# Regenerated PE, ACT and DVE step orders for the dense phase, matched to the present slab list (Bv at slabs 22-25, Cv at 34-37)

A Trainium2 kernel in raw Bass, reviewed for correctness before it was run.

## The reference

~~~python
import jax, jax.numpy as jnp
from jax import lax
import numpy as np
D_MODEL = 1024
BATCH = 1
SEQ = 256
DEPTH = 2
CHUNK = 64
QBLK = 128
EPS = 1e-6
A_HEADS = 8
A_HEAD_DIM = 64
A_WIDTH = A_HEADS * A_HEAD_DIM
A_DECAY_LORA = 64
A_AAA_LORA = 64
A_GATE_LORA = 128
A_GN_EPS = 64e-5
A_DECAY_SCALE = 0.6065306597126334
A_SHIFT_COLS = 3 * A_WIDTH + A_DECAY_LORA + A_AAA_LORA + A_GATE_LORA
A_SPLIT_POINTS = (A_WIDTH, 2 * A_WIDTH, 3 * A_WIDTH, 3 * A_WIDTH + A_DECAY_LORA,
                  3 * A_WIDTH + A_DECAY_LORA + A_AAA_LORA)
B_HEADS = 8
B_HEAD_DIM = 64
B_WIDTH = B_HEADS * B_HEAD_DIM
C_HEADS = 4
C_QK_DIM = 64
C_V_DIM = 2 * C_QK_DIM
C_QK_COLS = C_HEADS * 2 * C_QK_DIM
C_WIDTH = C_HEADS * C_V_DIM
ROPE_THETA = 500000.0
C_ROT_DIMS = C_QK_DIM // 4
N_BRANCHES = 3
D_FF = 2816
CONV_WIDTH = 3
GROUP_POINTS = (A_SHIFT_COLS,
                A_SHIFT_COLS + 3 * B_WIDTH,
                A_SHIFT_COLS + 3 * B_WIDTH + 2 * C_QK_COLS + C_WIDTH)
IN_COLS = GROUP_POINTS[2] + N_BRANCHES * D_MODEL
kernel_name = "hybrid_rwkv7_stickbreak_diffattn_convffn"
def rms_norm(x, g):
    xf = x.astype(jnp.float32)
    y = xf * lax.rsqrt(jnp.mean(xf * xf, axis=-1, keepdims=True) + EPS)
    return (y * g.astype(jnp.float32)).astype(x.dtype)
def causal_shift(z, n):
    return jnp.pad(z, ((0, 0), (n, 0), (0, 0)))[:, :z.shape[1]]
def sweep_query_blocks(block_fn, q_list, kv_list):
    t_len = q_list[0].shape[2]
    outs = []
    for lo in range(0, t_len, QBLK):
        hi = lo + QBLK
        outs.append(block_fn(lo, *[q[:, :, lo:hi] for q in q_list],
                             *[z[:, :, :hi] for z in kv_list]))
    return jnp.concatenate(outs, axis=2)
def partial_rope(x, cos, sin):
    half = C_ROT_DIMS // 2
    x1, x2, xp = x[..., :half], x[..., half:C_ROT_DIMS], x[..., C_ROT_DIMS:]
    return jnp.concatenate([x1 * cos - x2 * sin, x1 * sin + x2 * cos, xp], axis=-1)
def rwkv7_time_mix(pa, mu, w0, w_up, a0, a_up, g_up, k_k, k_a, r_k, ln_w, ln_b):
    f32 = jnp.float32
    bsz, t_len, _ = pa.shape
    pa = pa + (causal_shift(pa, 1) - pa) * mu
    r, k, v, dw, da, dg = jnp.split(pa, A_SPLIT_POINTS, axis=-1)
    decay = jnp.exp(-A_DECAY_SCALE * jax.nn.sigmoid((w0 + jnp.tanh(dw) @ w_up).astype(f32)))
    a = jax.nn.sigmoid(a0 + da @ a_up)
    g = jax.nn.sigmoid(dg) @ g_up
    kk = k * k_k
    k = k * (1 + (a - 1) * k_a)
    heads = lambda z: z.reshape(bsz, t_len, A_HEADS, A_HEAD_DIM).astype(f32)
    r, k, v, a, kk, decay = heads(r), heads(k), heads(v), heads(a), heads(kk), heads(decay)
    kk = kk * lax.rsqrt(jnp.maximum(jnp.sum(kk * kk, axis=-1, keepdims=True), 1e-24))
    def step(S, inp):
        r_t, w_t, k_t, v_t, kk_t, a_t = inp
        sa = jnp.einsum('bhvk,bhk->bhv', S, -kk_t)
        S = (S * w_t[:, :, None, :] + sa[..., None] * (kk_t * a_t)[:, :, None, :]
             + v_t[..., None] * k_t[:, :, None, :])
        return S, jnp.einsum('bhvk,bhk->bhv', S, r_t)
    xs = tuple(jnp.swapaxes(z, 0, 1) for z in (r, decay, k, v, kk, a))
    S0 = jnp.zeros((bsz, A_HEADS, A_HEAD_DIM, A_HEAD_DIM), f32)
    _, o = lax.scan(step, S0, xs)
    o = jnp.swapaxes(o, 0, 1)
    mean = jnp.mean(o, axis=-1, keepdims=True)
    var = jnp.mean(jnp.square(o - mean), axis=-1, keepdims=True)
    o = ((o - mean) * lax.rsqrt(var + A_GN_EPS)).reshape(bsz, t_len, A_WIDTH)
    o = o * ln_w.astype(f32) + ln_b.astype(f32)
    bonus = jnp.sum(r * k * r_k.astype(f32), axis=-1, keepdims=True) * v
    o = o + bonus.reshape(bsz, t_len, A_WIDTH)
    return o.astype(pa.dtype) * g
def stick_breaking_attention(pb):
    f32 = jnp.float32
    bsz, t_len, _ = pb.shape
    q, k, v = (z.reshape(bsz, t_len, B_HEADS, B_HEAD_DIM).transpose(0, 2, 1, 3)
               for z in jnp.split(pb, 3, axis=-1))
    scale = B_HEAD_DIM ** -0.5
    def block(lo, qb, kb, vb):
        z = jnp.einsum('bhqd,bhkd->bhqk', qb, kb).astype(f32) * scale
        t = lo + jnp.arange(qb.shape[2])[:, None]
        s = jnp.arange(kb.shape[2])[None, :]
        mask = s < t
        log_skip = jnp.where(mask, jax.nn.log_sigmoid(-z), 0.0)
        later = lax.cumsum(log_skip, axis=3, reverse=True) - log_skip
        A = jnp.where(mask, jnp.exp(jax.nn.log_sigmoid(z) + later), 0.0)
        return jnp.einsum('bhqk,bhkd->bhqd', A.astype(vb.dtype), vb)
    o = sweep_query_blocks(block, (q,), (k, v))
    return o.transpose(0, 2, 1, 3).reshape(bsz, t_len, B_WIDTH)
def differential_attention(pc, lam_vecs, subln_g, lambda_init, cos, sin):
    f32 = jnp.float32
    bsz, t_len, _ = pc.shape
    q, k, v = jnp.split(pc, (C_QK_COLS, 2 * C_QK_COLS), axis=-1)
    qk_heads = lambda z: z.reshape(bsz, t_len, C_HEADS, 2, C_QK_DIM).transpose(3, 0, 2, 1, 4)
    q = partial_rope(qk_heads(q), cos, sin)
    k = partial_rope(qk_heads(k), cos, sin)
    v = v.reshape(bsz, t_len, C_HEADS, C_V_DIM).transpose(0, 2, 1, 3)
    lv = lam_vecs.astype(f32)
    lam = jnp.exp(jnp.sum(lv[0] * lv[1])) - jnp.exp(jnp.sum(lv[2] * lv[3])) + lambda_init
    scale = C_QK_DIM ** -0.5
    def block(lo, q1b, q2b, k1b, k2b, vb):
        q_chunk = (lo + jnp.arange(q1b.shape[2])) // CHUNK
        k_chunk = jnp.arange(k1b.shape[2]) // CHUNK
        mask = k_chunk[None, :] <= q_chunk[:, None]
        def attn_map(qb, kb):
            z = jnp.einsum('bhqd,bhkd->bhqk', qb, kb).astype(f32) * scale
            return jax.nn.softmax(jnp.where(mask, z, -jnp.inf), axis=-1)
        A = attn_map(q1b, k1b) - lam * attn_map(q2b, k2b)
        return jnp.einsum('bhqk,bhkd->bhqd', A.astype(vb.dtype), vb)
    o = sweep_query_blocks(block, (q[0], q[1]), (k[0], k[1], v))
    o = rms_norm(o, subln_g) * (1.0 - lambda_init)
    return o.transpose(0, 2, 1, 3).reshape(bsz, t_len, C_WIDTH)
def conv_ffn(h, w_up, conv_w, conv_b, w_down):
    u = h @ w_up
    u = conv_b + sum(conv_w[j] * causal_shift(u, CONV_WIDTH - 1 - j) for j in range(CONV_WIDTH))
    gate, val = jnp.split(u, 2, axis=-1)
    return (jax.nn.silu(gate) * val) @ w_down
def setup_inputs(seed: int = 0) -> dict:
    key = jax.random.key(seed)
    ks = iter(jax.random.split(key, 40))
    nrm = lambda shape, scale: scale * jax.random.normal(next(ks), shape, jnp.float32)
    L, D = DEPTH, D_MODEL
    return {
        'x': nrm((BATCH, SEQ, D), 1.0),
        'norm_mix_g': 1.0 + nrm((L, D), 0.02),
        'norm_ffn_g': 1.0 + nrm((L, D), 0.02),
        'w_in': nrm((L, D, IN_COLS), D ** -0.5),
        'rwkv_mu': jax.random.uniform(next(ks), (L, A_SHIFT_COLS), jnp.float32),
        'rwkv_w0': nrm((L, A_WIDTH), 0.5),
        'rwkv_w_up': nrm((L, A_DECAY_LORA, A_WIDTH), 0.5 * A_DECAY_LORA ** -0.5),
        'rwkv_a0': nrm((L, A_WIDTH), 0.5),
        'rwkv_a_up': nrm((L, A_AAA_LORA, A_WIDTH), 0.5 * A_AAA_LORA ** -0.5),
        'rwkv_g_up': nrm((L, A_GATE_LORA, A_WIDTH), A_GATE_LORA ** -0.5),
        'rwkv_k_k': 0.85 + nrm((L, A_WIDTH), 0.05),
        'rwkv_k_a': 1.0 + nrm((L, A_WIDTH), 0.05),
        'rwkv_r_k': nrm((L, A_HEADS, A_HEAD_DIM), 0.1),
        'rwkv_ln_w': 1.0 + nrm((L, A_WIDTH), 0.02),
        'rwkv_ln_b': nrm((L, A_WIDTH), 0.02),
        'diff_lambda': nrm((L, 4, C_QK_DIM), 0.1),
        'diff_subln_g': 1.0 + nrm((L, C_V_DIM), 0.02),
        'w_branch_a': nrm((L, A_WIDTH, D), A_WIDTH ** -0.5),
        'w_branch_b': nrm((L, B_WIDTH, D), B_WIDTH ** -0.5),
        'w_branch_c': nrm((L, C_WIDTH, D), C_WIDTH ** -0.5),
        'w_out': nrm((L, D, D), D ** -0.5),
        'ffn_w_up': nrm((L, D, 2 * D_FF), D ** -0.5),
        'ffn_conv_w': nrm((L, CONV_WIDTH, 2 * D_FF), CONV_WIDTH ** -0.5),
        'ffn_conv_b': nrm((L, 2 * D_FF), 0.02),
        'ffn_w_down': nrm((L, D_FF, D), D_FF ** -0.5),
        'norm_final_g': 1.0 + nrm((D,), 0.02),
    }
def reference(x, norm_mix_g, norm_ffn_g, w_in, rwkv_mu, rwkv_w0, rwkv_w_up, rwkv_a0,
              rwkv_a_up, rwkv_g_up, rwkv_k_k, rwkv_k_a, rwkv_r_k, rwkv_ln_w, rwkv_ln_b,
              diff_lambda, diff_subln_g, w_branch_a, w_branch_b, w_branch_c, w_out,
              ffn_w_up, ffn_conv_w, ffn_conv_b, ffn_w_down, norm_final_g):
    t_len = x.shape[1]
    inv_freq = ROPE_THETA ** (-jnp.arange(0, C_ROT_DIMS, 2, dtype=jnp.float32) / C_ROT_DIMS)
    ang = jnp.arange(t_len, dtype=jnp.float32)[:, None] * inv_freq[None, :]
    cos, sin = jnp.cos(ang).astype(x.dtype), jnp.sin(ang).astype(x.dtype)
    for l in range(DEPTH):
        h = rms_norm(x, norm_mix_g[l])
        proj = h @ w_in[l]
        pa, pb, pc, pg = jnp.split(proj, GROUP_POINTS, axis=-1)
        oa = rwkv7_time_mix(pa, rwkv_mu[l], rwkv_w0[l], rwkv_w_up[l], rwkv_a0[l], rwkv_a_up[l],
                            rwkv_g_up[l], rwkv_k_k[l], rwkv_k_a[l], rwkv_r_k[l],
                            rwkv_ln_w[l], rwkv_ln_b[l])
        ob = stick_breaking_attention(pb)
        lambda_init = 0.8 - 0.6 * float(np.exp(-0.3 * l))
        oc = differential_attention(pc, diff_lambda[l], diff_subln_g[l], lambda_init, cos, sin)
        ga, gb, gc = jnp.split(jax.nn.sigmoid(pg), N_BRANCHES, axis=-1)
        merged = ga * (oa @ w_branch_a[l]) + gb * (ob @ w_branch_b[l]) + gc * (oc @ w_branch_c[l])
        x = x + merged @ w_out[l]
        x = x + conv_ffn(rms_norm(x, norm_ffn_g[l]), ffn_w_up[l], ffn_conv_w[l],
                         ffn_conv_b[l], ffn_w_down[l])
    return rms_norm(x, norm_final_g)
_drawn_inputs = setup_inputs
def setup_inputs(seed=0):
    import zlib
    import numpy as np
    out = dict(_drawn_inputs(seed))
    spreads = {}
    factors = {'norm_ffn_g': 2.879,
     'rwkv_k_k': 8.0,
     'rwkv_ln_w': 7.148,
     'rwkv_ln_b': 6.401,
     'diff_lambda': 5.249,
     'diff_subln_g': 4.801,
     'ffn_conv_b': 2.954,
     'norm_final_g': 2.794}
    for name, (base, spread) in spreads.items():
        noise = np.random.default_rng([zlib.crc32(name.encode()), seed]).standard_normal(out[name].shape)
        drawn = base * np.exp(spread * noise) if base else spread * noise
        out[name] = __import__('jax').numpy.asarray(drawn.astype(out[name].dtype))
    for name, factor in factors.items():
        out[name] = (out[name] * factor).astype(out[name].dtype)
    return out
~~~

## The kernel before

This version failed with a data race:

~~~text
RaceCondition: Single-core race (core 0)
WRITE(sb_vb) without proper synchronization with prior op WRITE(sb_vb) which is Activation instruction #99, but this WRITE is only synchronized with Activation instructions through #94.
Prior Instruction I-6845 : ACT Activation wait:S[slab_done]>=24 out=[dt.float32@sb_vb_set:[[1024, 128], [1, 512]]] in=[dt.float32@psum_set:[[4096, 128], [1, 512]], 0, dt.float32@sb_rs_set+256:[[258, 128], [1, 1]], 0] func=ActivationFunctionType.Copy  update:S[emptied_act]++1
Current Instruction I-6848 : ACT Activation wait:S[slab_done]>=25 out=[dt.float32@sb_vb_set:[[1024, 128], [1, 512]]] in=[dt.float32@psum_set:[[4096, 128], [1, 512]], 0, dt.float32@sb_rs_set+256:[[258, 128], [1, 1]], 0] func=ActivationFunctionType.Copy  update:S[emptied_act]++1
~~~

Parts that the change does not touch are left out, as marked.

~~~python
from contextlib import ExitStack
import concourse.bass as bass
from concourse import mybir
F32 = mybir.dt.float32
F32R = mybir.dt.float32r
F16 = mybir.dt.float16
ALU = mybir.AluOpType
ACT = mybir.ActivationFunctionType
AX = mybir.AxisListType
P = 128
T = 256
D = 1024
KT = D // P
C = 128
HD = 64
AH = 8
CH = 4
BW = 512
BT = BW // P
FT = 2816 // P
SLAB = 1024
RING = 4
AHEAD = 3
DECAY_SCALE = 0.6065306597126334
A_SLABS = 14
DENSE = ([("A", j) for j in range(A_SLABS)]
         + [("Bq", c) for c in range(BT)] + [("Bk", c) for c in range(BT)] + [("Bv", i) for i in range(4)]
         + [("Cq", c) for c in range(BT)] + [("Ck", c) for c in range(BT)] + [("Cv", i) for i in range(4)]
         + [("G", g) for g in range(2 * KT)]
         + [s for i in range(4) for s in (("G", 2 * KT + 2 * i), ("BR", 0, i), ("G", 2 * KT + 2 * i + 1))]
         + [("BR", *bc) for bc in ((1, 0), (1, 1), (1, 2), (2, 0), (1, 3), (2, 1), (2, 2), (2, 3))]
         + [("O", c) for c in range(KT)])
FFN0 = len(DENSE)
SLABS = FFN0 + 3 * FT
FU = 4
FTURNS = (FT - 2) // FU
OUTS, OUT_OF = [], {}
for _n, _s in enumerate(DENSE):
    if _s[0] in ("Bv", "Cv"):
        if _s[1] == 0:
            OUT_OF[_n] = [len(OUTS), len(OUTS) + 1]
            OUTS += ["act", "act"]
        else:
            OUT_OF[_n] = OUT_OF[_n - 1]
    else:
        OUT_OF[_n] = [len(OUTS)]
        OUTS.append("dve")
BANK = [0, 1, 2, 5] + [(m - 4) % 3 for m in range(4, len(OUTS) - KT)] + [5, 6, 7, 3] * 2
BEFORE = {m: max(p for p in range(m) if BANK[p] == BANK[m]) for m in range(len(OUTS)) if BANK[m] in BANK[:m]}
EMPTIED = {m: OUTS[:m + 1].count(OUTS[m]) for m in range(len(OUTS))}
WORK = [
    ("xs", 0), ("norm", 0), ("lam",), ("lora",), ("up",), ("upg",), ("kkq",), ("kk",), ("kkn",), ("prepa",),
    ("prepb",), ("rk",), ("bon",), ("blk",), ("sel",), ("natv",), ("sol", 0), ("natk",), ("sol", 1), ("mat", 0,
    "ab"), ("sol", 2), ("mat", 0, "akb"), ("sol", 3), ("mat", 1, "ab"), ("sol", 4), ("mat", 1, "akb"), ("back",),
    ("place", 0), ("m1", 0, 16), ("m1", 1, 16), ("dxy", 0, 16), ("dxy", 1, 16), ("m1", 0, 32), ("m1", 1, 32),
    ("dxy", 0, 32), ("dxy", 1, 32), ("m1", 0, 64), ("m1", 1, 64), ("dxy", 0, 64), ("dxy", 1, 64), ("place", 1),
    ("rhs0", 0), ("rhs0", 1), ("u0", 0), ("u0", 1), ("s1", 0), ("s1", 1), ("rhs1", 0), ("rhs1", 1), ("u1", 0),
    ("u1", 1), ("o", 0), ("o", 1), ("mat", 2, "ab"), ("mat", 2, "akb"), ("mat", 3, "ab"), ("mat", 3, "akb"), ("m1",
    2, 16), ("m1", 3, 16), ("dxy", 2, 16), ("dxy", 3, 16), ("m1", 2, 32), ("m1", 3, 32), ("dxy", 2, 32), ("dxy", 3,
    32), ("m1", 2, 64), ("m1", 3, 64), ("dxy", 2, 64), ("dxy", 3, 64), ("rhs0", 2), ("rhs0", 3), ("u0", 2), ("u0",
    3), ("s1", 2), ("s1", 3), ("rhs1", 2), ("rhs1", 3), ("u1", 2), ("u1", 3), ("o", 2), ("o", 3), ("gn1",), ("bz",
    0), ("gn2",), ("btri", 0), ("bz", 1), ("gn3",), ("rope", 0), ("bav", 0), ("btri", 1), ("bz", 2), ("rope", 1),
    ("gn4",), ("bav", 1), ("bz", 3), ("btri", 2), ("bav", 2), ("btri", 3), ("bav", 3), ("cs", 0, 0), ("gsig", 0),
    ("cs", 0, 1), ("gsig", 1), ("ct", 0), ("cs", 1, 0), ("cs", 1, 1), ("cav", 0), ("ct", 1), ("cs", 2, 0), ("cs", 2,
    1), ("cav", 1), ("ct", 2), ("cs", 3, 0), ("cs", 3, 1), ("cav", 2), ("ct", 3), ("cav", 3), ("crms",), ("gsig",
    2), ("gsig", 3), ("xs", 1)]
def placed(text):
    out, rest = [], list(WORK)
    for word in text.split():
        kind, _, span = word[0], word[0], word[1:]
        if kind == "+":
            for _ in range(int(span or 1)):
                out.append(rest.pop(0))
        else:
            first, _, last = span.partition("-")
            out += [(kind, n) for n in range(int(first), int(last or first) + 1)]
    return out + rest
STEPS = placed(
    "+ D0-2 +2 D3-4 + D5 + D6 + D7-9 + D10 + D11 +3 D12-15 + D16 +5 D17-18 +2 D19 +4 D20 +2 D21 +3 D22-25 +10 D26 "
    "+5 D27 +2 D28 +2 D29 +2 D30 +2 D31 +2 D32 +2 D33 + D34 + D35 +10 D36 +4 D37 +2 D38 +4 D39 +2 D40 +2 D41 +2 "
    "D42 + D43 +2 D44-45 +5 D46 + D47-48 + D49-51 +3 D52-55 +2 D56 +4 D57-59 + D60 +4 D61-63 +4 D64-65 +4 D66-67 "
    "+ D68 + D69 +2 D70-71 + D72-81 + ")
ACT_STEPS = placed(
    "+ D0-2 +2 E0-1 D3 E2 D4 + D5 E3-4 D6 + E5 D7 E6 + D8-9 + E7-8 D10 E9 + E10 D11 E11 + D12 + D13-14 + E12-13 "
    "D15 + E14 +3 D16-17 +2 D18-19 +6 D20 +2 E15 D21 E16 D22 +3 E17-18 D26 D23-25 E23-25 +2 E19 +7 D27 + E20 +4 "
    "D28 +2 E21 +3 E28-29 + D29-31 + E30 +5 E31 +2 D32-34 + D35 E32 +3 E33-34 +5 E35 + D36 +2 D37-38 E36 +11 E40 "
    "D39-40 + E41 + D41 E42-44 +2 D42 E45-46 D43 + D44 + E47 + D45 + D46 E48 + E49 + D47 E50 + E51 + D48 + D49 "
    "E52 D50 E53 D51 E54 + E55 +2 D52 + D53-54 E56-57 + E58 D55-56 +2 D57 + E59-60 +2 D58-59 E61 +3 E62 + D60-62 "
    "E63 D63 +2 E64 + D64 + E65 + D65 E66 +4 E67 D66-67 E68 D68 +2 E69-70 D69-70 E71 + E72 D71-72 E73 + D73 E74 "
    "D74 + D75 E75 D76 E76 D77 E77-78 D78-80 E79-81 D81 + ")
DVE_STEPS = placed(
    "+ D0-1 + D2 E0-3 D3 + E4 D4 + D5-6 + E5-6 + D7 E7 D8 + D9 E8-9 D10 E10 + E11 + D11-12 E12 + E13 D13 E14 +2 "
    "D14 E15 D15 +5 D16 E16 D17-18 +2 E17 D19 E18-19 +4 D20 E20 +2 D21 +3 D22-25 E23-25 +7 E21 +2 E28 +4 D26 +2 "
    "D27 +2 D28 +4 D29 E29 + D30-31 +2 E30-31 D32 +2 E32 + D33 + D34 + D35 E33 +2 E34 +5 E35 +3 D36 +2 E36 +6 D37 "
    "+ D38 +3 E40 D39-40 + D41 + E41 +2 D42 + E42-43 +2 D43-44 E44-45 + D45 + E46 D46 E47 D47 E48 +2 D48 + D49-50 "
    "E49-51 +3 D51 E52 D52-53 E53 + D54 E54 +2 D55 + D56 + E55-56 +2 D57 +2 E57-58 D58-59 E59-60 +3 D60-61 E61 "
    "D62 + D63 + E62 +2 D64 +2 D65 E63-65 +2 D66 + D67 + D68 E66 D69 E67 + E68-69 D70 + E70-71 D71 E72 D72-73 E73 "
    "D74 + E74 D75 + E75-76 D76 E77 D77 E78 D78-79 E79-80 D80 E81 D81 + ")
TIMES = {}
ORD = {}
for _s in STEPS:
    ORD[_s] = TIMES.get(_s[0], 0)
    TIMES[_s[0]] = ORD[_s] + 1
X_STEP = {s: i for i, s in enumerate(s for s in STEPS if s[0] == "dxy" and s[2] < 64)}
X_STEPS = len(X_STEP)
CF = {"ident": (0, 128), "ones": (128, 128), "bones": (256, 128), "pad0": (384, 128), "triN": (512, 128),
      "onesN": (640, 128), "cos": (768, 256), "sin": (1024, 256), "rowL": (1280, 128), "rowR": (1408, 64),
      "eps": (1472, 1), "gneps": (1473, 1), "kkb": (1474, 1), "one": (1475, 1), "zero": (1476, 1), "quart": (1477, 4)}
NCF = 1482
BASE = 16
LEVELS = (16, 32, 64)
CB = {"maskS": (0, 128), "maskI": (128, 128)}
CB.update({f"level{z}": (256 + 64 * i, 64) for i, z in enumerate(LEVELS[:-1])})
NCB = 256 + 64 * (len(LEVELS) - 1)
PM, _o = {}, 0
for _name, _w in (("g", 8), ("mu", 14), ("w0", 4), ("a0", 4), ("k_k", 4), ("k_a", 4), ("r_k", 4), ("ln_w", 4),
                  ("ln_b", 4), ("subln", 1), ("lam", 4), ("li", 1), ("omli", 1), ("wa_up", 512), ("g_up", 512)):
    PM[_name] = (_o, _w)
    _o += _w
NPM = _o + _o % 2
UPS = PM["wa_up"][0]
X_PART = [slice(0, 2), slice(2, 4), slice(4, 8)]
HALF = [slice(0, SLAB // 2), slice(SLAB // 2, SLAB)]
NPF = 8 + 8 * FT
ACT_OWN = {"turn": 0, "layer": 20}
DVE_OWN = {"turn": 8, "layer": 124}
class Own:
    def __init__(self, eng, sem, counts):
        self.eng, self.sem, self.counts = eng, sem, counts
        self.base, self.n = 0, 0
    def mark(self, ins):
        ins.then_inc(self.sem, 1)
        self.n += 1
        return self.n
    def wait(self, n=None):
        self.eng.wait_ge(self.sem, self.base + (self.n if n is None else n))
def hybrid_blocks(nc, x_t, w_in, mix_in, ffn_in, fin_in, cf_in, cb_in, y_out):
    DEPTH = w_in.shape[0] // SLABS
    with ExitStack() as ctx:
        def sb(name, shape, dt=F32):
            return ctx.enter_context(nc.sbuf_tensor("sb_" + name, shape, dt))
        def sem(name):
            return ctx.enter_context(nc.semaphore(name))
        raw = sb("raw", [P, RING, SLAB])
        hi = sb("hi", [P, RING, SLAB], F32R)
        lo = sb("lo", [P, RING, SLAB], F32R)
        x = sb("x", [P, KT, T])
        hh = sb("hh", [P, KT, T], F32R)
        hl = sb("hl", [P, KT, T], F32R)
        oh = sb("oh", [P, 3 * BT, T], F32R)
        ol = sb("ol", [P, 3 * BT, T], F32R)
        rw = sb("rw", [P, 11 * 1024 + 8])
        inv = sb("inv", [P, 6400])
        yf = sb("yf", [P, 2, 4, C])
        qb = sb("qb", [P, BT, T])
        kb = sb("kb", [P, BT, T])
        vb = sb("vb", [P, 2, BW])
        qc = sb("qc", [P, BT, T])
        kc = sb("kc", [P, BT, T])
        vc = sb("vc", [P, 2, BW])
        cf = sb("cf", [P, NCF])
        cb = sb("cb", [P, NCB], F16)
        pm = sb("pm", [P, NPM])
        pf = sb("pf", [P, NPF])
        fin = sb("fin", [P, KT])
        omu = sb("omu", [P, 32])
        small = sb("small", [P, 64])
        s0 = sb("s0", [P, BT, HD])
        rs = sb("rs", [P, T + 2])
        def cst(name):
            a, n = CF[name]
            return cf[:, a:a + n]
        def unit(i, n=1):
            return rw[:, i * 1024:(i + n) * 1024]
        def tiles(i, n=1):
            return unit(i, n).rearrange("p (c t) -> p c t", t=T)
        R, K, V, KKt, A_, SG = [tiles(i) for i in (0, 1, 2, 4, 5, 6)]
        AR = unit(8, 2).rearrange("p (c h a t) -> p c h a t", c=BT, h=2, a=2)
        SQ, SB = tiles(8), tiles(9)
        PP = rw[:, 10240:10240 + 8 * (C + 1)].rearrange("p (n t) -> p n t", t=C + 1)
        DD, DG = rw[:, 10240:10496], rw[:, 10496:10752]
        Vn = unit(10).rearrange("p (h c) -> p h c", h=2)
        BKn = unit(7).rearrange("p (a c) -> p a c", a=2)
        RHS = rw[:, 6144:6144 + 256].rearrange("p (c n) -> p c n", c=2)
        NU = rw[:, 6400:6400 + 512].rearrange("p (c h n) -> p c h n", c=2, h=2)
        OT = KKt
        GATE_UNIT = (1, 2, 5, 0, 3, 4)
        HF = unit(0, 2).rearrange("p (c t) -> p c t", t=T)
        XSQ = unit(2, 2).rearrange("p (c t) -> p c t", t=T)
        MG = unit(6, 2).rearrange("p (c t) -> p c t", t=T)
        BTMP = unit(8, 2).rearrange("p (b s c t) -> p b s c t", b=2, s=2, t=T)
        TMP = qb[:, 0:2, :]
        UM = unit(8).rearrange("p (s t) -> p s t", s=4)
        CV = unit(9).rearrange("p (s t) -> p s t", s=4)
        ABT = inv[:, 0:2048].rearrange("p (c i n) -> p c i n", c=2, i=4)
        KBT = inv[:, 2048:4096].rearrange("p (c i n) -> p c i n", c=2, i=4)
        X = inv[:, 4096:4608].rearrange("p (c i n) -> p c i n", c=2, i=4)
        Y = inv[:, 4608:5120].rearrange("p (c i n) -> p c i n", c=2, i=4)
        M1 = inv[:, 5120:5632].rearrange("p (c i n) -> p c i n", c=2, i=4)
        BLK = [slice(HD * b, HD * (b + 1)) for b in range(2)]
        OTHER = BLK[::-1]
        QUART = cst("quart")
        BIN = qc[:, 0, :]
        BTMP16 = qc[:, 1, 0:128]
        BA, BX = [kc[:, a:a + 2, :].rearrange("p c t -> p (c t)") for a in (0, 2)]
        BXT = BA
        BOUT = [vc[:, a, :].rearrange("p (n d k) -> p n d k", d=2, k=16) for a in range(2)]
        W1 = AB = [inv[:, a:a + 768].rearrange("p (h n) -> p h n", h=2) for a in (0, 1536)]
        SP = [inv[:, a:a + 768].rearrange("p (h n) -> p h n", h=2) for a in (768, 2304)]
        PARTNER = [tiles(8), tiles(9)]
        PC = inv[:, 2304:3328].rearrange("p (s m n) -> p s m n", s=2, m=2)
        ATC = inv[:, 3328:4352].rearrange("p (s k t) -> p s k t", s=2, k=2)
        OC = inv[:, 4352:5376].rearrange("p (c t) -> p c t", c=CH)
        OSQ = inv[:, 5376:6400].rearrange("p (c t) -> p c t", c=CH)
        psum = ctx.enter_context(nc.psum_tensor("psum", [P, 8, 512], F32))
        bank = [psum[:, i, :] for i in range(8)]
        def banks(b, n=2):
            return psum[:, b:b + n, :]
        def mask(name):
            a, n = CB[name]
            return cb[:, a:a + n]
        def par(name, i=0, n=1):
            a = PM[name][0]
            return pm[:, a + i:a + i + n]
        raw_in = [sem(f"raw_in{i}") for i in range(RING)]
        hi_done = sem("hi_done")
        lo_done = sem("lo_done")
        slab_done = sem("slab_done")
        emptied = {"act": sem("emptied_act"), "dve": sem("emptied_dve")}
        const_in, fin_loaded = sem("const_in"), sem("fin_loaded")
        x_in = [sem(f"x_in{b}") for b in range(3)]
        first_in = sem("first_half_in")
        first_hi, first_lo = sem("first_half_hi"), sem("first_half_lo")
        down_done = sem("down_done")
        scaled = sem("scaled")
        zeros_set, zeros_used = sem("zeros_set"), sem("zeros_used")
        ups_in_s = sem("low_rank_in")
        mix_in_s, ffn_in_s = sem("mix_params_in"), sem("ffn_params_in")
        square_done = sem("square_done")
        squared = sem("squared")
        rms_inv = sem("rms_inv")
        split_h, split_l = sem("split_h"), sem("split_l")
        merged_h, merged_l = sem("merged_h"), sem("merged_l")
        x_ready = sem("x_ready")
        mixed_now = sem("mixed_now")
        mixed = sem("mixed")
        partner_in = [sem("query_partners_in"), sem("key_partners_in")]
        gates_ready = sem("gates_ready")
        merged_b, merged = sem("merged_b"), sem("merged")
        y_ready, y_stored = sem("y_ready"), sem("y_stored")
        up_scaled = sem("up_scaled")
        tap2, conv_done = sem("tap2"), sem("conv_done")
        silu_done, prod_done, prod_h, prod_l = sem("silu_done"), sem("prod_done"), sem("prod_h"), sem("prod_l")
        pe_ = {k: sem("pe_" + k) for k in TIMES
               if k not in ("D", "E", "xs", "gsig", "prepa", "prepb", "rk", "kkn", "kkq", "lora", "gn3", "gn4", "rope",
                            "sel", "sol", "back", "place")}
        act_ = {k: sem("act_" + k) for k in TIMES
                if k not in ("D", "E", "xs", "norm", "prepa", "prepb", "bon", "mat", "m1", "dxy", "rhs0", "s1", "rhs1",
                             "rope", "gsig", "blk", "sol", "place")}
        dve_ = {k: sem("dve_" + k) for k in TIMES
                if k not in ("D", "E", "xs", "norm", "lora", "up", "kkq", "natv", "natk", "u0", "u1", "o", "gsig",
                             "ct", "cav", "blk", "back")}
        dve_mid = {k: sem("dve_mid_" + k) for k in ("lam", "prepb", "bon", "cs", "crms", "place")}
        act_mid = {k: sem("act_mid_" + k) for k in ("up", "crms")}
        x_done = sem("x_done")
        ones_set = sem("ones_set")
        rates_decayed = sem("rates_decayed")
        act_own_s, dve_own_s = sem("act_own"), sem("dve_own")
        block = ctx.enter_context(nc.Block())
        def n_of(kind, l, k):
            return l * TIMES[kind] + k
        def n_out(l, m):
            return emptied[OUTS[m]], l * OUTS.count(OUTS[m]) + EMPTIED[m]
        OUT_BV, OUT_CV = OUT_OF[DENSE.index(("Bv", 3))][1], OUT_OF[DENSE.index(("Cv", 3))][1]
        OUT_BK, OUT_CQ, OUT_CK, OUT_O = (OUT_OF[DENSE.index(k)][0] for k in (("Bk", 3), ("Cq", 3), ("Ck", 3), ("O", 0)))
        def ahead_in(split, l, i, n):
            split(None, (n + AHEAD) % RING, l * SLABS + 3 * FU * i + n,
                  l * (16 * SLABS // RING) + (16 * 3 * FU // RING) * i + 16 * ((n + AHEAD) // RING + 1))
        def tap(col, k):
            return pf[:, bass.ds(col + k, 1)]
        def gate(g, c, n=1):
            i = GATE_UNIT[2 * g + c // BT]
            return tiles(i)[:, c % BT:c % BT + n, :]
        def on_diagonal(v):
            src = banks(4).rearrange("p h (k n) -> p (h k) n", n=HD)[:, :, BASE * v:BASE * (v + 1)]
            return BIN.rearrange("p (q k) -> p k q", k=16), src
        def a_tile(j):
            if j < 2:
                return (DD, DG)[j][:, :]
            return (K, R, V)[(j - 2) // BT][:, (j - 2) % BT, :]
        @block.sync
        def _(sp):
            def load_x(b):
                k = X_PART[b]
                sp.dma_start(x[:, k, :], x_t[:, k, :]).then_inc(x_in[b], 16)
            sp.dma_start(raw[:, 0, HALF[0]], w_in[0, :, HALF[0]]).then_inc(first_in, 16)
            load_x(0)
            sp.dma_start(raw[:, 0, HALF[1]], w_in[0, :, HALF[1]]).then_inc(raw_in[0], 16)
# ... lines 299 to 1484 left out
def lay_out(a):
    import numpy as np
    L = a["w_in"].shape[0]
# ... lines 1488 to 1537 left out
_INS = ["x_t", "w_stream", "mix_par", "ffn_par", "final_g", "const_f", "const_b"]
def kernel(**inputs):
# ... lines 1540 to 1544 left out
    args = [nc.dram_tensor(n, arrays[n].shape, mybir.dt.from_np(arrays[n].dtype), kind="ExternalInput").ap()
            for n in _INS]
    y = nc.dram_tensor("y_t", (P, KT, T), F32, kind="ExternalOutput").ap()
# ... lines 1548 to 1552 left out
~~~

## The change

The three step lists fix the order in which each engine interleaves slab work (`D`), bank emptying (`E`) and the RWKV and attention steps of `WORK`. The change re-derives them for the present `DENSE`, where the four Bv slabs and the four Cv slabs each accumulate into one pair of outputs. Each pair is therefore emptied once, by `E25` and `E37`, after its last slab. This removes the early `E23` and `E24` that wrote `vb` several times, and places splits and emptyings where the engines have room.

~~~diff
--- before.py
+++ after.py
@@ -75,28 +75,28 @@
             first, _, last = span.partition("-")
             out += [(kind, n) for n in range(int(first), int(last or first) + 1)]
     return out + rest
 STEPS = placed(
-    "+ D0-2 +2 D3-4 + D5 + D6 + D7-9 + D10 + D11 +3 D12-15 + D16 +5 D17-18 +2 D19 +4 D20 +2 D21 +3 D22-25 +10 D26 "
-    "+5 D27 +2 D28 +2 D29 +2 D30 +2 D31 +2 D32 +2 D33 + D34 + D35 +10 D36 +4 D37 +2 D38 +4 D39 +2 D40 +2 D41 +2 "
-    "D42 + D43 +2 D44-45 +5 D46 + D47-48 + D49-51 +3 D52-55 +2 D56 +4 D57-59 + D60 +4 D61-63 +4 D64-65 +4 D66-67 "
-    "+ D68 + D69 +2 D70-71 + D72-81 + ")
+    "+ D0-2 +2 D3-4 + D5 + D6 + D7-9 + D10 + D11 +3 D12-15 + D16 +4 D17-18 +2 D19 +4 D20 +2 D21 +2 D22 +2 D23-25 "
+    "+10 D26 +5 D27 +2 D28 +2 D29 +2 D30 +2 D31 +2 D32 +2 D33 + D34 + D35 +10 D36 +4 D37 +2 D38 +4 D39 +2 D40 +2 "
+    "D41 +2 D42 + D43 +2 D44-45 +5 D46 + D47-48 + D49-51 +3 D52-55 +2 D56 +4 D57-59 + D60 +4 D61-63 +4 D64-65 +4 "
+    "D66-67 + D68 + D69 +2 D70-71 + D72-81 + ")
 ACT_STEPS = placed(
     "+ D0-2 +2 E0-1 D3 E2 D4 + D5 E3-4 D6 + E5 D7 E6 + D8-9 + E7-8 D10 E9 + E10 D11 E11 + D12 + D13-14 + E12-13 "
-    "D15 + E14 +3 D16-17 +2 D18-19 +6 D20 +2 E15 D21 E16 D22 +3 E17-18 D26 D23-25 E23-25 +2 E19 +7 D27 + E20 +4 "
-    "D28 +2 E21 +3 E28-29 + D29-31 + E30 +5 E31 +2 D32-34 + D35 E32 +3 E33-34 +5 E35 + D36 +2 D37-38 E36 +11 E40 "
-    "D39-40 + E41 + D41 E42-44 +2 D42 E45-46 D43 + D44 + E47 + D45 + D46 E48 + E49 + D47 E50 + E51 + D48 + D49 "
-    "E52 D50 E53 D51 E54 + E55 +2 D52 + D53-54 E56-57 + E58 D55-56 +2 D57 + E59-60 +2 D58-59 E61 +3 E62 + D60-62 "
-    "E63 D63 +2 E64 + D64 + E65 + D65 E66 +4 E67 D66-67 E68 D68 +2 E69-70 D69-70 E71 + E72 D71-72 E73 + D73 E74 "
-    "D74 + D75 E75 D76 E76 D77 E77-78 D78-80 E79-81 D81 + ")
+    "D15 + E14 + D16-17 +3 D18-19 +6 D20 +2 E15 D21 E16 D22 +2 E17-18 D23 +4 E19 D24 +8 E20 D25 +6 E21 E25-26 "
+    "D26-28 E27 +4 E28 +2 D29-30 + D31 +2 D32 E29 + E30 + E31 +6 E32 D33-35 E33 +10 E37 D36-37 + E38 + D38 +2 E39 "
+    "+ E40-41 + D39 +3 E42-43 D40-41 E44 +3 D42-43 E45 +3 E46 D44 +2 E47 + E48 D45 + D46 E49 + D47 E50 D48 E51 +2 "
+    "E52 D49-51 + E53-55 +3 D52-54 E56 +2 E57 D55-56 E58 + E59 +5 D57-59 E60 D60 E61 D61 + E62 + D62 E63 +4 E64 "
+    "D63-64 E65 D65 +4 E66-67 D66-67 E68-69 D68-69 +2 E70 + D70 E71 D71 +2 D72 E72 D73 E73 D74 E74-75 D75-77 "
+    "E76-78 D78-79 E79 D80 E80 D81 E81 + ")
 DVE_STEPS = placed(
     "+ D0-1 + D2 E0-3 D3 + E4 D4 + D5-6 + E5-6 + D7 E7 D8 + D9 E8-9 D10 E10 + E11 + D11-12 E12 + E13 D13 E14 +2 "
-    "D14 E15 D15 +5 D16 E16 D17-18 +2 E17 D19 E18-19 +4 D20 E20 +2 D21 +3 D22-25 E23-25 +7 E21 +2 E28 +4 D26 +2 "
-    "D27 +2 D28 +4 D29 E29 + D30-31 +2 E30-31 D32 +2 E32 + D33 + D34 + D35 E33 +2 E34 +5 E35 +3 D36 +2 E36 +6 D37 "
-    "+ D38 +3 E40 D39-40 + D41 + E41 +2 D42 + E42-43 +2 D43-44 E44-45 + D45 + E46 D46 E47 D47 E48 +2 D48 + D49-50 "
-    "E49-51 +3 D51 E52 D52-53 E53 + D54 E54 +2 D55 + D56 + E55-56 +2 D57 +2 E57-58 D58-59 E59-60 +3 D60-61 E61 "
-    "D62 + D63 + E62 +2 D64 +2 D65 E63-65 +2 D66 + D67 + D68 E66 D69 E67 + E68-69 D70 + E70-71 D71 E72 D72-73 E73 "
-    "D74 + E74 D75 + E75-76 D76 E77 D77 E78 D78-79 E79-80 D80 E81 D81 + ")
+    "D14 E15 D15 +4 D16 E16 D17-18 +2 E17 D19 E18-19 +4 D20 E20 +2 D21 +2 D22 +9 E21 E25 D23-25 +5 D26 E26 +4 "
+    "D27-28 +2 E27-28 D29 +2 E29 + D30 +2 D31 +2 D32 E30 + E31 +6 E32 D33 E33 D34-35 +11 E37 D36-37 + D38 + E38 "
+    "+4 D39 + E39 + E40 +2 D40-41 E41 +2 E42 + D42 E43 D43 E44 D44 E45 D45 +5 D46 + D47 E46-48 +3 D48 E49 D49-50 "
+    "E50 D51 E51 +4 D52-53 +2 E52-53 D54 E54-55 D55-56 E56 +3 E57 +3 D57-58 E58 D59-60 E59 + D61 +2 D62 E60-62 "
+    "D63 +3 D64-65 E63 +3 D66 E64-65 + E66 D67 E67-68 D68 E69 D69 +2 D70 E70 D71 + E71 + D72 + E72-73 D73 E74 D74 "
+    "E75 D75-76 E76-77 D77 E78 D78 E79 D79 E80 D80 E81 D81 + ")
 TIMES = {}
 ORD = {}
 for _s in STEPS:
     ORD[_s] = TIMES.get(_s[0], 0)
~~~

## The check

The check is the build for the chip, then a run in the instruction-level simulator with its race detector on. The run must end, and the outputs must be finite and agree with the reference within bounds. The ways it can end:

A. it passes
B. a data race: two accesses to the same memory (SBUF, PSUM or DRAM) that nothing orders, a PSUM bank conflict among them
C. a semaphore race: a wait that different increments can meet, or an increment or clear that is not ordered with a wait and can change what the wait sees
D. deadlock or hang: instructions wait on each other for ever, whether the build finds the cycle, the simulator stops, or the run times out
E. NaN or inf turns up in an output or on the way
F. wrong values: finite, but they differ from the reference by more than the check allows
G. a read of memory that was never written or still holds another tile's data, or an access out of bounds
H. the build refuses the kernel: no space, an operand or instruction that the hardware rules do not allow, or a check of the builder such as low-precision accumulation
I. the chip stops the program with an error

## The review, before the run

Most of the engine bodies are not shown. What follows rests on the step lists, the tables and the names of the semaphores.

**The old race.** Bv slabs 22-25 share outputs 22 and 23. The old ACT list ran `E23-25`, so `vb` was written after slab 23 and again after slab 24. The new ACT and DVE lists hold E0-21, E25-33 and E37-81, each once. That is 76 steps, which equals 82 slabs minus six shared ones. This cause is gone.

**Completeness.** D0-81 appears once in order in all three lists. The `+` counts sum to 121 in each, the length of `WORK`. `ORD` and `X_STEP` keep their meaning because the order of `WORK` is unchanged.

**Ring.** `D n` splits slab n+3 into slot (n+3)%4, last used by slab n-1. PE `D n` needs the splits of step n-3. Walking PE D12-D26 against ACT and DVE, every needed split comes earlier. For example, D25 needs `D22`, which DVE runs before `back`.

**Banks 0-2 up to D26.** From output 7 on, a dense output waits for the output three before it. D22 opens outputs 22 and 23 (banks 0 and 1) and needs E19 and E20, which DVE runs earlier. D26 is output 24 (bank 2) and needs E21, which DVE runs at work count 35. These are safe.

**D27.** Slab 27 is output 25, and `BANK[25]` = (25-4)%3 = 0. `BANK[22]` = 18%3 = 0, so `BEFORE[25]` = 22. The earlier race report agrees: the ACT write to `vb[:, 0]` reads `psum` at offset 0. Since `OUTS[22]` is "act" and `EMPTIED[22]` is 1, PE at D27 must wait for `emptied_act` >= 1 in layer 0. Only ACT's E25 supplies that now.

- PE: `... D23-25 +10 D26 +5 D27 +2 D28`. The count before D27 is 43, so works 0-42 (through `rhs0 1`) are done. `u0 0` (index 43) comes after D27.
- ACT: `D24 +8 E20 D25 +6 E21 E25-26`. The count is 38 before `+6` and 44 after it. That group is `dxy 0 64`, `dxy 1 64`, `place 1`, `rhs0 0`, `rhs0 1`, `u0 0`. So ACT runs `u0 0` before E25.
- `u0` has a `pe_` and an `act_` semaphore but no `dve_` one. PE produces it and ACT empties it, so ACT must wait for PE's `u0 0`.

This is a cycle. PE D27 waits for ACT E25, E25 stands behind ACT `u0 0`, that waits for PE `u0 0`, and PE `u0 0` stands behind D27. Each list is issued in program order, so nothing can step around it. E25 precedes D28 (bank 1, output 23), as a slab-minus-three rule would ask, but bank 0 is needed one slab sooner.

**Cv.** Outputs 32 and 33 use banks 1 and 2. D39 and D40 need E37. ACT runs E37 at count 71, before `u0 2`, so this pair is placed correctly.

**Second doubt.** If DVE's split subtracts ACT's `hi`, DVE D26 (count 40) needs ACT D26 (count 44, after `u0 0`). ACT's `u0 0` in turn needs DVE `rhs0 0`, which follows DVE D26. DVE D29 (46) against ACT D29 (50, after `u1 0`) has the same form. The split code is not shown, so this stays a suspicion.

**Aliases.** `E26` writes `qc`, which overlays `BIN`, before DVE's `place 1`. `place` appears to read `BOUT` in `vc`, so this is probably safe, but it is a possible race. Shapes, dtypes and numerics are untouched.

The least trusted place is ACT's `+6 E21 E25-26` against PE's `+5 D27`.

Chances: A 5%, B 8%, C 3%, D 79%, E 1%, F 2%, G 1%, H 1%, I 0%.

Forecast: D

## The result

The version deadlocked.

~~~text
DeadlockException: Deadlock detected!
simulate(): machine quiescent with 51 timeline(s) still parked — deadlock:
  core 0 I-1073: parked on DeviceAcquire { device: Engine { engine: PE, component: WAIT_STAGE }, role: OTHER, parts: DeviceParts { mask: 65535, mode: 0 } }
  core 0 I-1073: parked on SemWait { wait: SyncWait { sync_type: semaphore, id: 107, ant_name: Some("emptied_act"), wait_mode: sem_ge_imm, wait_value: Some(1), wait_reg: None }, receive_overhead_ns: 29 }
  core 0 I-1074: parked on DeviceAcquire { device: Engine { engine: PE, component: WAIT_STAGE }, role: OTHER, parts: DeviceParts { mask: 65535, mode: 0 } }
  core 0 I-1075: parked on DeviceAcquire { device: Engine { engine: PE, component: WAIT_STAGE }, role: OTHER, parts: DeviceParts { mask: 65535, mode: 0 } }
  core 0 I-1076: parked on DeviceAcquire { device: Engine { engine: PE, component: WAIT_STAGE }, role: OTHER, parts: DeviceParts { mask: 65535, mode: 0 } }
  core 0 I-1077: parked on DeviceAcquire { device: Engine { engine: PE, component: WAIT_STAGE }, role: OTHER, parts: DeviceParts { mask: 65535, mode: 0 } }
  core 0 I-1078: parked on DeviceAcquire { device: Engine { engine: PE, component: WAIT_STAGE }, role: OTHER, parts: DeviceParts { mask: 65535, mode: 0 } }
  core 0 I-1079: parked on DeviceAcquire { device: Engine { engine: PE, component: WAIT_STAGE }, role: OTHER, parts: DeviceParts { mask: 65535, mode: 0 } }
  core 0 I-1080: parked on DeviceAcquire { device: Engine { engine: PE, component: WAIT_STAGE }, role: OTHER, parts: DeviceParts { mask: 65535, mode: 0 } }
  core 0 I-1090: parked on Devi
~~~

## The repair

A later version passed the same check. Against the failing version:

~~~diff
--- before.py
+++ after.py
@@ -70,38 +70,37 @@
         kind, _, span = word[0], word[0], word[1:]
         if kind == "+":
             for _ in range(int(span or 1)):
                 out.append(rest.pop(0))
         else:
             first, _, last = span.partition("-")
             out += [(kind, n) for n in range(int(first), int(last or first) + 1)]
     return out + rest
 STEPS = placed(
-    "+ D0-2 +2 D3-4 + D5 + D6 + D7-9 + D10 + D11 +3 D12-15 + D16 +4 D17-18 +2 D19 +4 D20 +2 D21 +2 D22 +2 D23-25 "
-    "+10 D26 +5 D27 +2 D28 +2 D29 +2 D30 +2 D31 +2 D32 +2 D33 + D34 + D35 +10 D36 +4 D37 +2 D38 +4 D39 +2 D40 +2 "
-    "D41 +2 D42 + D43 +2 D44-45 +5 D46 + D47-48 + D49-51 +3 D52-55 +2 D56 +4 D57-59 + D60 +4 D61-63 +4 D64-65 +4 "
-    "D66-67 + D68 + D69 +2 D70-71 + D72-81 + ")
+    "+ D0-2 +3 D3-5 + D6 +2 D7-10 +3 D11 +2 D12-16 + D17-18 +4 D19 +2 D20 +4 D21 + D22 +2 D23 +2 D24-25 +2 D26 +3 "
+    "D27 +5 D28 +5 D29 +2 D30 +4 D31 +2 D32 +2 D33 +2 D34 +2 D35 +14 D36 +2 D37 +4 D38 +2 D39 +2 D40 +2 D41 + D42 "
+    "+3 D43 + D44 +5 D45-47 +3 D48-50 +2 D51 +5 D52-54 +3 D55-56 + D57 +4 D58-59 +3 D60 + D61-62 + D63 + D64 +2 "
+    "D65 + D66-81 + ")
 ACT_STEPS = placed(
-    "+ D0-2 +2 E0-1 D3 E2 D4 + D5 E3-4 D6 + E5 D7 E6 + D8-9 + E7-8 D10 E9 + E10 D11 E11 + D12 + D13-14 + E12-13 "
-    "D15 + E14 + D16-17 +3 D18-19 +6 D20 +2 E15 D21 E16 D22 +2 E17-18 D23 +4 E19 D24 +8 E20 D25 +6 E21 E25-26 "
-    "D26-28 E27 +4 E28 +2 D29-30 + D31 +2 D32 E29 + E30 + E31 +6 E32 D33-35 E33 +10 E37 D36-37 + E38 + D38 +2 E39 "
-    "+ E40-41 + D39 +3 E42-43 D40-41 E44 +3 D42-43 E45 +3 E46 D44 +2 E47 + E48 D45 + D46 E49 + D47 E50 D48 E51 +2 "
-    "E52 D49-51 + E53-55 +3 D52-54 E56 +2 E57 D55-56 E58 + E59 +5 D57-59 E60 D60 E61 D61 + E62 + D62 E63 +4 E64 "
-    "D63-64 E65 D65 +4 E66-67 D66-67 E68-69 D68-69 +2 E70 + D70 E71 D71 +2 D72 E72 D73 E73 D74 E74-75 D75-77 "
-    "E76-78 D78-79 E79 D80 E80 D81 E81 + ")
+    "+ D0-2 +2 D3 E0 D4 E1 + E2-4 D5 E5 D6 + D7 E6 + E7 D8 + E8 D9-11 E9 + E10 + D12-13 E11-12 +2 D14 E13-18 D15 "
+    "E19-20 + D16 + D17 + D18 +3 D19-20 + E21 +2 D21 +4 D22-23 +2 D24 +3 D25 + D26 E25-29 D27 E30 + E31 +3 D28 + "
+    "E32-33 +5 D29-30 +9 D31-32 +2 D33 +2 D34 +3 D35 + D36 +16 D37 E37-38 + D38 +3 E39-64 D39 E65-67 +3 D40 "
+    "E68-69 + D41 +2 D42 + E70 D43 +4 D44 + D45 +2 D46 +2 D47 + D48 + D49 +2 D50-51 +5 D52-54 +3 D55 +2 D56 +3 "
+    "D57 + D58-59 +4 D60-62 +2 D63-65 + D66-67 + D68 + D69-70 E71 D71-73 E72-73 D74 E74 D75-76 E75 D77 E76-77 D78 "
+    "E78 D79 E79 D80 E80 D81 E81 + ")
 DVE_STEPS = placed(
-    "+ D0-1 + D2 E0-3 D3 + E4 D4 + D5-6 + E5-6 + D7 E7 D8 + D9 E8-9 D10 E10 + E11 + D11-12 E12 + E13 D13 E14 +2 "
-    "D14 E15 D15 +4 D16 E16 D17-18 +2 E17 D19 E18-19 +4 D20 E20 +2 D21 +2 D22 +9 E21 E25 D23-25 +5 D26 E26 +4 "
-    "D27-28 +2 E27-28 D29 +2 E29 + D30 +2 D31 +2 D32 E30 + E31 +6 E32 D33 E33 D34-35 +11 E37 D36-37 + D38 + E38 "
-    "+4 D39 + E39 + E40 +2 D40-41 E41 +2 E42 + D42 E43 D43 E44 D44 E45 D45 +5 D46 + D47 E46-48 +3 D48 E49 D49-50 "
-    "E50 D51 E51 +4 D52-53 +2 E52-53 D54 E54-55 D55-56 E56 +3 E57 +3 D57-58 E58 D59-60 E59 + D61 +2 D62 E60-62 "
-    "D63 +3 D64-65 E63 +3 D66 E64-65 + E66 D67 E67-68 D68 E69 D69 +2 D70 E70 D71 + E71 + D72 + E72-73 D73 E74 D74 "
-    "E75 D75-76 E76-77 D77 E78 D78 E79 D79 E80 D80 E81 D81 + ")
+    "+ D0-1 + E0 D2 +3 E1-3 D3 E4-5 D4-5 E6 + D6 + E7 D7-8 E8-9 D9-10 E10 + D11 E11 + D12 + E12 D13 E13 + E14-15 "
+    "D14 + D15-17 + D18 E16 +2 E17-18 D19 +2 D20 E19 +2 E20 +4 E21 + D21-22 +3 D23 E25 +3 D24 +3 E26 D25 +4 D26 + "
+    "D27-28 E27 +7 D29 E28 +2 D30 + E29 + D31 + D32 E30-31 D33 +2 E32 + E33 +2 D34 +2 D35 +2 D36 +3 E37 +13 D37 "
+    "+3 D38 E38 D39 +3 E39 + D40 E40 + D41-42 +2 E41 D43 E42 + E43 +2 E44 +2 D44-45 + D46 E45-46 + E47 +2 D47 + "
+    "E48 + E49 D48-50 +2 D51 E50 +2 E51 + E52 + D52 + E53 D53 + D54 + E54 + E55 D55 +2 D56 E56 +3 E57 + D57-58 "
+    "E58 + D59 E59 + E60 +2 D60 E61 D61-62 + D63 E62-63 D64 E64 D65 + E65 D66 + D67 E66-67 + E68 D68-69 E69 D70 "
+    "E70 D71 E71 D72 E72-73 D73-74 E74-75 D75-77 E76-78 D78-79 E79-80 D80-81 E81 + ")
 TIMES = {}
 ORD = {}
 for _s in STEPS:
     ORD[_s] = TIMES.get(_s[0], 0)
     TIMES[_s[0]] = ORD[_s] + 1
 X_STEP = {s: i for i, s in enumerate(s for s in STEPS if s[0] == "dxy" and s[2] < 64)}
 X_STEPS = len(X_STEP)
 CF = {"ident": (0, 128), "ones": (128, 128), "bones": (256, 128), "pad0": (384, 128), "triN": (512, 128),
       "onesN": (640, 128), "cos": (768, 256), "sin": (1024, 256), "rowL": (1280, 128), "rowR": (1408, 64),
~~~

## Why

The fault lies between two lists. In `STEPS` it is `+10 D26 +5 D27 +2 D28`, read on PE. In `ACT_STEPS` it is `D24 +8 E20 D25 +6 E21 E25-26`. Each engine's instructions follow its own list.

**What PE waits for.** Slabs 22-25 (Bv) share outputs 22 and 23, so slab 26 is output 24 and slab 27 is output 25. `BANK` gives (25-4)%3 = 0 and (22-4)%3 = 0, so `BEFORE[25]` is 22. `OUTS[22]` is the first "act" entry, so `EMPTIED[22]` is 1. `n_out` then gives `emptied_act` and 1 in layer 0. The tool prints exactly this: I-1073 on PE is parked on `emptied_act` with `wait_value: Some(1)`. I-1074 to I-1080, also on PE, are parked on `WAIT_STAGE` behind it.

**Order on PE.** The `+` counts before D27 sum to 43, so works 0-42 are done, ending with `("rhs0", 1)`. `("u0", 0)` is work 43 and stands after D27.

**Order on ACT.** The counts sum to 38 at D25 and 44 at E25. The last six works are 38-43: `dxy 0 64`, `dxy 1 64`, `place 1`, `rhs0 0`, `rhs0 1`, `u0 0`. So `u0 0` stands before E25.

**The cycle.** `u0` has semaphores in `pe_` and `act_` and none in `dve_`, so PE produces it and ACT takes it on. PE D27 waits for ACT E25. ACT E25 stands behind ACT `u0 0`, which needs PE `u0 0`, and that stands behind PE D27. Neither list can move on. In the list before the change, ACT reached `E23-25` at count 28 with PE's D27 at 43. That order raced, but it did not have this cycle.

**The repair.** In the new ACT list the counts reach 30 at `+3 D25 + D26 E25-29`. In the new PE list they reach 28 at `+2 D24-25`, 30 at D26 and 33 at `+3 D27`. Everything ACT does before E25 therefore needs at most PE's works 0-29 and D25, all of which precede PE's D27. The wait and the bank rule remain, and the order now satisfies them. This is a cure.

The repair rewrites all three lists, and most of that is rescheduling. The parts before D22 and the long tails have nothing to do with this cycle. For instance, ACT now has `E39-64` ahead of its D39. That version passed, so those ACT `E` steps cannot all wait for their slabs. The outputs that `OUTS` gives to ACT are emptied at E25 and E37.

A small change against this cycle would move E25 one work earlier: `+5 E21 E25 + E26` in place of `+6 E21 E25-26`. This is not run.

**What is not settled.** The printed part of the message names no ACT or DVE entry, so ACT parked at `u0 0` is inferred from the counts. A second cycle may also exist if the DVE split needs ACT's. DVE has D26 at count 40, ACT has it at 44, and `rhs0 0` (work 41) and `u0 0` (work 43) lie between. The repair puts ACT's D26 at 30 and DVE's at 37, which would remove that one too. If it is real, the small change alone would not be enough.

## On a chip

Yes, it should hang on a chip too, though no chip run is shown. The Trainium skill's page on debugging hangs names an unsatisfiable set of semaphore waits as a cause. Its TensorE page says that PE only pulls weight loads forward and keeps matmuls in program order, so the matmuls of `u0 0` could not pass D27.

## The review in hindsight

The review was right, in letter and in place. The deciding step was to compute D27's predecessor instead of trusting a fixed distance: `BEFORE[25]` = 22, hence `emptied_act` >= 1. It then counted works on both sides, 43 before PE's D27 and 44 before ACT's E25, and found that the one work between them, `u0 0`, passes from PE to ACT. The tool's semaphore name and value match that prediction.

It also saw why the order could look correct. E25 stands before D28, which suits a rule of slab minus three, while the shared Bv outputs bring bank 0 back one slab sooner.

It kept the split doubt as a suspicion, which was proper. The printed message neither confirms nor excludes it.

## What to carry to other kernels

When several engines each follow their own fixed order, check every cross-engine wait by position: take the waiter's place in its list and the signaller's place in the other, and look at the work that lies between them. One work that passes between the same two engines the other way, placed before the signaller and after the waiter, closes a cycle. Where units of work share an output, derive bank reuse from the output number and not from the unit number. Curing a race by moving a buffer's emptying later calls for this check on whoever reuses the bank.
